# A change to a kernel

A Trainium2 kernel in raw Bass. Each change is traced through the code before it is run; then its result is given, and at the end why.

## The inputs

From the reference program:

~~~python
D_MODEL = 1024
BATCH = 1
SEQ = 512
DEPTH = 2
D_NSA = 512
D_LRU = 512
D_CONV = 512
D_MIX = D_NSA + D_LRU + D_CONV
HEAD_DIM = 64
N_HEADS = D_NSA // HEAD_DIM
N_KV = 2
N_REP = N_HEADS // N_KV
KV_W = N_KV * HEAD_DIM
L_CMP = 32
S_CMP = 16
CMP_HIDDEN = 256
L_SLC = 64
K_SEL = 16
WINDOW = 512
Q_BLOCK = 128
N_BRANCH = 3
ROPE_THETA = 10000.0
LRU_BLOCKS = 8
LRU_BLOCK_W = D_LRU // LRU_BLOCKS
LRU_CONV = 4
LRU_C = 8.0
CONV_K = 31
EPS = 1e-6
NEG = -1e30
FORCE = 1e4
COL_SIZES = (D_NSA, KV_W, KV_W, KV_W, KV_W, KV_W, KV_W, N_HEADS * N_BRANCH,
             D_NSA, D_LRU, D_LRU, D_CONV, D_CONV, D_CONV)
N_IN = D_NSA * 2 + KV_W * 6 + N_HEADS * N_BRANCH + D_LRU * 2 + D_CONV * 3
GRID_W = 64
MEM_LEN = 256
NEG_2 = -1e30
A_HEADS = 8
A_KV_HEADS = 2
B_HEADS = 8
B_KV_HEADS = 2
B_WINDOW = 128
C_HEADS = 8
C_Q_RANK = 256
C_KV_RANK = 128
C_NOPE = 64
C_ROPE = 32
C_V = 64
D_HEADS = 8
D_WIN_R = 8
D_WIN_C = 16
X_HEADS = 4
X_HEAD_DIM = 128
IN_AB = sum(AB_SIZES)
def setup_inputs(seed=0):
    out = dict(first_inputs(seed))
    for name, value in second_inputs(seed + 1).items():
        if name != "x":
            out[name + "_2"] = value
    return out
def setup_inputs(seed=0):
    import zlib
    import numpy as np
    out = dict(_drawn_inputs(seed))
    spreads = {}
    factors = {'norm_g': 3.485,
     'b_gate': 8.0,
     'cmp_pos': 8.0,
     'lru_b_a': 8.0,
     'lru_b_i': 8.0,
     'conv_dw_b': 3.587,
     'conv_ln_g': 6.511,
     'conv_ln_b': 7.163,
     'g_mix_2': 3.475,
     'g_qa_2': 8.0,
     'g_ka_2': 8.0,
     'sink_b_2': 64.0,
     'g_cq_2': 8.0,
     'g_ckv_2': 8.0,
     'rpb_d_2': 6.407,
     'g_xq_2': 7.287,
     'g_mem_2': 4.42}
    for name, (base, spread) in spreads.items():
        noise = np.random.default_rng([zlib.crc32(name.encode()), seed]).standard_normal(out[name].shape)
        drawn = base * np.exp(spread * noise) if base else spread * noise
        out[name] = __import__('jax').numpy.asarray(drawn.astype(out[name].dtype))
    for name, factor in factors.items():
        out[name] = (out[name] * factor).astype(out[name].dtype)
    return out
~~~

## The kernel

This version passes the check below. Parts that the changes do not touch are left out, as marked.

~~~python
from contextlib import ExitStack
import numpy as np
import concourse.bass as bass
from concourse import mybir
F32 = mybir.dt.float32
F32R = mybir.dt.float32r
I32 = mybir.dt.int32
ALU = mybir.AluOpType
ACT = mybir.ActivationFunctionType
AX = mybir.AxisListType
P = 128
T = 512
NT = T // P
D = 1024
DC = D // P
LAYERS = 2
HD = 64
# ... lines 18 to 50 left out
class Strip:
    def __init__(self, part, kind, idx, weight, layer, col, chunks, operand, width=P, cols=T, twice=False, stat=None):
        self.part, self.kind, self.idx, self.weight, self.layer = part, kind, idx, weight, layer
# ... lines 54 to 57 left out
        if kind in HEAD_KINDS:
            first = col - P * idx + HD * idx
# ... lines 60 to 62 left out
        self.at, self.k, self.m, self.w, self.strip = at, k, m, w, strip
        self.whole = strip.whole
        self.pool = not self.whole and not (strip.part[0] in ("XK", "XV") and k)
def plan():
    strips = []
    def add(*a, **k):
        strips.append(Strip(*a, **k))
    for l in range(LAYERS):
        for c in range(4):
            for kind in ("z_lru", "u_lru", "glu_b", "glu_a", "z_conv"):
                add(("A", l), kind, c, "w_in", l, COLS[kind] + P * c, DC, ("h1", l))
        b = [("k_c", 0), ("v_c", 0), ("q", 0), ("c", 0, 0), ("q", 1), ("c", 0, 1), ("q", 2), ("d", 0), ("q", 3), ("c", 1, 0),
             ("k_s", 0), ("c", 1, 1), ("v_s", 0), ("d", 1), ("k_w", 0), ("g", 0), ("v_w", 0),
             ("z_nsa", 0), ("z_nsa", 1), ("z_nsa", 2), ("z_nsa", 3)]
        for kind, *i in b:
# ... lines 78 to 81 left out
            else:
                add(("B", l), kind, i[0], "w_in", l, COLS[kind] + P * i[0], DC, ("h1", l))
        for c in range(4):
            add(("PW", l), "pw2", c, "conv_w_pw2", l, P * c, 4, ("un", l))
        for c in range(DC):
# ... lines 87 to 98 stand in the diff
            for c in range(2):
                add(("DN", 0), "cq", c, "w_in_cd_2", 0, P * c, DC, ("h2", l))
            add(("DN", 0), "ckv", 0, "w_in_cd_2", 0, 256, DC, ("h2", l))
            add(("DN", 0), "krope", 0, "w_in_cd_2", 0, 320, DC, ("h2", l), width=96)
            for half in range(2):
                for kind, col in (("qd", 416), ("kd", 928), ("vd", 1440)):
                    for c in range(2):
                        add(("DN", half), kind, c, "w_in_cd_2", 0, col + P * (2 * half + c), DC, ("h2", l))
            for half in range(2):
                for i in range(4):
                    add(("C", half), "uq", i, "w_uq_2", 0, 96 * (4 * half + i), 2, ("cq",), width=96)
                    add(("C", half), "ukv", i, "w_ukv_2", 0, P * (4 * half + i), 1, ("ckv",))
            for c in range(DC):
                add(("OUT2", l), "resid", c, "w_out_cd_2", 0, P * c, DC, ("mix2", l), stat=("h3", l))
        for c in range(4):
            add(("XK", l), "xk", c, "w_xkv_2", l, P * c, DC, ("mem", l), cols=MEM)
        for c in range(4):
            add(("XV", l), "xv", c, "w_xkv_2", l, 512 + P * c, DC, ("mem", l), cols=MEM)
        for c in range(4):
            add(("XQ", l), "xq", c, "w_xq_2", l, P * c, DC, ("h3", l))
        for c in range(DC):
# ... lines 120 to 128 left out
    at, pieces = 0, []
# ... lines 130 to 166 left out
def build(nc, stream, x_in, mem_in, pos_in, par_in, const_in, extra_in, lruw_in, bias_in, out, counts):
    STRIPS, PIECES, _ = plan()
    new = {}
    first_pass = counts is None
    with ExitStack() as ctx:
# ... lines 172 to 178 left out
        def mark(topic, key=None, by=1):
            seen = new.setdefault(topic, {})
            seen["#"] = seen.get("#", 0) + by
            assert key is None or key not in seen, (topic, key)
            if key is not None:
                seen[key] = seen["#"]
            return sem(topic), by
        def after(topic, key=None):
            if key is None:
                return sem(topic), new[topic]["#"]
            if first_pass:
                return sem(topic), 1
            return sem(topic), counts[topic][key]
# ... lines 192 to 197 left out
        side_hi = sb("side_hi", [P, 11, T], F32R)
        side_lo = sb("side_lo", [P, 11, T], F32R)
# ... lines 200 to 204 left out
        cos_t = sb("cos_t", [P, T])
        sin_t = sb("sin_t", [P, T])
# ... lines 207 to 214 left out
        CONV_W = 4 * (PAD + T)
        conv_area = sb("conv_area", [P, CONV_W + 5 * T])
        u_conv = conv_area[:, 0:CONV_W].rearrange("p (c t) -> p c t", c=4)
        acc = conv_area[:, CONV_W:CONV_W + 4 * T].rearrange("p (c t) -> p c t", c=4)
        TEMP = 11 * T
        temp = sb("temp", [P, TEMP])
        def tmp(i, n=T):
            return temp[:, i * T:i * T + n]
        bank = [ctx.enter_context(nc.psum_tensor(f"bank{i}", [P, T], F32)) for i in range(8)]
        def C(name):
            a, w = CONST_AT[name]
            return consts[:, a:a + w]
# ... lines 227 to 253 left out
        def tiles(part):
            kind = part[0]
            out = []
            def qk(hi, lo, chunk, rows, cols):
                return hi[rows, chunk, cols], lo[rows, chunk, cols]
            if kind == "NSA":
                for j in range(4):
                    for i, br in [(None, 0)] + [(i, br) for i in range(NT) for br in (1, 2)]:
                        for r in range(2):
                            h = j + 4 * r
                            rows = slice(HD * r, HD * r + HD)
                            t = dict(scale=HD ** -0.5, sink=None, size=18, width=HD, y=ybuf[:, j, :], chunks=[j], r=r)
                            if br == 0:
                                qs = [slice(P * b, P * b + P) for b in range(NT)]
                                t.update(q=[qk(side_hi, side_lo, j, rows, q) for q in qs], k=(kc_hi[rows, r, :], kc_lo[rows, r, :]),
                                         nk=NT * CMP_PAD, mask=C("cmp_mask"), pos=r, gate=gates[:, :, 3 * h], cmp=True,
                                         pv=[(vcz[:, b, r, :], q) for b, q in enumerate(qs)])
                            else:
                                qs, nk = slice(P * i, P * i + P), P * (i + 1)
                                t.update(q=qk(side_hi, side_lo, j, rows, qs), k=qk(side_hi, side_lo, 3 + br, rows, slice(0, nk)),
                                         nk=nk, mask=C("causal")[:, 384 - P * i:384 - P * i + nk], pos=2 + 4 * i + 2 * (br - 1) + r,
# ... lines 275 to 280 stand in the diff
                for j in range(len(heads) // 2):
                    for i in range(NT):
                        for r in range(2):
                            h = j + 4 * r if kind in ("A2", "B2") else 2 * j + r
                            qs = slice(P * i, P * i + P)
# ... lines 286 to 293 stand in the diff
                                    a = P * (lo - i + 1)
                                    mask = extra("band")[:, a:a + P * (hi - lo)]
                                    sink = PR("sink", 0, h)
                                    yc = 4 + j
                            elif kind == "C2":
                                rows = slice(0, 96)
                                q = qk(side_hi, side_lo, h, rows, qs)
                                v, kchunk, scale, yc = h, 4 + h, 96 ** -0.5, 2 * half + j
                            else:
                                q = qk(side_hi, side_lo, j, rows, qs)
                                v, kchunk, yc = h, 4 + j, 4 + 2 * half + j
                                mask = bias_t[:, h, 7 - 2 * i:15 - 2 * i, :].rearrange("p a b -> p (a b)")
                            k = qk(side_hi, side_lo, kchunk, rows, ks)
                            nk = ks.stop - ks.start
                            pv = [vz[:, v, ks.start // P + b, :] for b in range(nk // P)]
                            out.append(dict(q=q, k=k, nk=nk, mask=mask, scale=scale, sink=sink, gate=None, pv=pv, cmp=False, r=r,
                                            size=2, pos=r, width=HD, y=ybuf[:, yc, qs], chunks=[yc], qs=slice(0, P), start=True, stop=True))
            else:
                for pair in range(2):
                    for i in range(NT):
                        for r in range(2):
                            h = 2 * pair + r
                            qs = slice(P * i, P * i + P)
# ... lines 317 to 331 left out
        sq, sq_sum = [acc[:, 0, :], acc[:, 1, :]], acc[:, 2, :]
        mem_sq, mem_sq_sum = [tmp(0, MEM), tmp(1, MEM)], tmp(2, MEM)
        u_lru, xc, lr, li, la, gb = tmp(0, T + 3), temp[:, T + 8:2 * T + 8], temp[:, 2 * T + 8:3 * T + 8], \
            temp[:, 3 * T + 8:4 * T + 8], temp[:, 4 * T + 8:5 * T + 8], temp[:, 5 * T + 8:6 * T + 8]
        lruw = temp[:, 6 * T + 8:6 * T + 8 + 8 * P].rearrange("p (c m) -> p c m", c=8)
        raws, raw = [tmp(0), tmp(1), tmp(5), tmp(8)], [tmp(0), tmp(1)]
        rt, rr = tmp(2), tmp(3)
        vraw = [tmp(4), tmp(5)]
# ... lines 340 to 344 left out
        hs, hm, vcb = [tmp(6), tmp(7)], tmp(5), tmp(9)
        krb = tmp(10)
        E = [tmp(i) for i in range(E_RING)]
        PT = [tmp(E_RING + i) for i in range(PT_RING)]
        gbuf = [tmp(0), tmp(1)]
        upb, actf = tmp(2), tmp(3)
        mstd = tmp(5, MEM)
# ... lines 352 to 361 stand in the diff
                return [(C("rot"), "cmp")]
            if s.kind == "uq":
                return [(extra("rotc"), s.idx)]
            if s.kind == "krope":
                return [(extra("rotc"), "krope")]
            return []
        UNITS = []
# ... lines 369 to 373 left out
        PROGRAM = [("tables",)]
        for l in range(LAYERS):
            PROGRAM += [("norm", ("h1", l), "norm_g", l), ("strips", ("A", l)), ("strips", ("B", l)), ("end",),
                        ("attend", ("NSA", l)), ("split", ("mix", l), (7,)), ("strips", ("PW", l))]
            if l == 1:
                PROGRAM += [("tables2", "2d")]
# ... lines 380 to 388 stand in the diff
                    PROGRAM += ([("bias", 1)] if half else []) + [("strips", ("DN", half)), ("end",), ("attend", ("D2", half))]
                for half in range(2):
                    PROGRAM += [("strips", ("C", half)), ("end",)]
                    if half == 1:
                        PROGRAM += [("mem", l)]
                    PROGRAM += [("attend", ("C2", half))]
            PROGRAM += [("split", ("mix2", l), (7,)), ("strips", ("OUT2", l)), ("strips", ("XK", l)), ("strips", ("XV", l)),
                        ("norm", ("h3", l), "g_xq", l), ("strips", ("XQ", l)), ("end",), ("attend", ("X2", l)),
                        ("split", ("mix3", l), (2, 3)), ("strips", ("XO", l)), ("norm", ("h4", l), "g_ffn", l)]
            for half in range(2):
                PROGRAM += [("strips", ("FF", l, half)), ("strips", ("DOWN", l, half))]
                if (l, half) == (0, 0):
                    PROGRAM += [("tables2", "c")]
        PROGRAM += [("final",)]
        FACTOR = {}
        for l in range(LAYERS):
            FACTOR.update({("A", l): ("h1", l), ("AB", 0) if l == 0 else ("DN", 0): ("h2", l), ("XK", l): ("mem", l),
# ... lines 406 to 410 left out
        LAST_USE = {("h2", 0): part_range(STRIPS, ("OUT", 1))[-1], ("h1", 1): part_range(STRIPS, ("OUT", 0))[-1],
                    ("h2", 1): part_range(STRIPS, ("FF", 0, 1))[-1]}
# ... lines 413 to 415 left out
        DEFER = {PROGRAM[i][1] for i in range(len(PROGRAM) - 1) if PROGRAM[i][0] == "strips" and PROGRAM[i + 1][0] == "norm"
                 and PROGRAM[i][1][0] in ("OUT", "XO", "DOWN")}
        BEFORE_ATTENTION = {PROGRAM[i][1] for i in range(len(PROGRAM) - 1) if PROGRAM[i][0] == "strips" and PROGRAM[i + 1][0] == "end"
                            and PROGRAM[i][1][0] != "PW"}
        FOLLOWS = {}
        for i, step in enumerate(PROGRAM):
            if step[0] == "attend":
                FOLLOWS[step[1]] = next(part_range(STRIPS, st[1])[0] for st in PROGRAM[i:] if st[0] == "strips")
        TURNS = [s.n for s in STRIPS if s.kind in ("v_s", "v_w", "v", "vd", "ukv", "xv")]
        for i, n in enumerate(TURNS):
            STRIPS[n].turn = i
        ATT, Y_GROUP, at_tile, at_group = {}, {}, 0, 0
        held = {}
# ... lines 429 to 435 stand in the diff
                    t["bank"] = banks[(at_tile - ts[0]["a"]) % len(banks)]
                    t["held"] = held.get(t["bank"])
                    held[t["bank"]] = at_tile
                    t["first"], t["last"] = t["pos"] == 0, t["pos"] == t["size"] - 1
                    at_tile += 1
                    at_group += t["last"]
                    for c in t["chunks"]:
                        Y_GROUP[family, c] = t["g"]
                ATT[step[1]] = ts
        ENDS = 0
        for i, step in enumerate(PROGRAM):
            if step[0] == "end":
                PROGRAM[i] = ("end", ENDS)
# ... lines 449 to 463 left out
        def mixed_chunk(name, k):
            if name[0] == "mix":
                return (4, 0, 8)[k // 4] + k % 4
            return (k + 4) % 8 if name == ("mix2", 1) else k
        def extras(part):
            ex = {}
            def at(i, *stage):
                ex.setdefault(i, []).append(stage)
            kind = part[0]
            if kind == "NSA":
# ... lines 474 to 477 left out
                for c in range(4):
                    at(14 + c, "ln_centre", l, c)
                    at(37 + c, "ln_scale", l, c)
                    at(72 + c // 2, "ln_silu", l, c)
                    at(74 + c // 2, "ln_split", l, c)
                    at(48 + c, "split", ("mix", l), c)
                at(30, "ln_var", l)
                at(32, "ln_factor", l)
# ... lines 486 to 496 stand in the diff
                at(16, "split", ("mix2", 1), 6)
            elif kind == "X2":
                for k in range(2):
                    at(16 + k, "split", ("mix3", part[1]), k)
            return ex
        LN_MEAN, LN_V, LN_R, LN_T = small[:, 76:80], small[:, 64:68], small[:, 68:72], small[:, 72:76]
        def sums_of(name):
            m, f = name[0] == "mem", name[0] == "first"
            a = 64 + 12 * (m or f)
            n = (MEM if m else T) // P
            if f:
                buf, total = [u_conv[:, 0, PAD:], u_conv[:, 1, PAD:]], u_conv[:, 2, PAD:]
            else:
                buf, total = (mem_sq, mem_sq_sum) if m else (sq, sq_sum)
# ... lines 511 to 518 stand in the diff
                return vraw[s.idx], (2 * s.idx, 2 * s.idx + 1)
# ... lines 520 to 525 stand in the diff
        def head_sums(n):
            k = STRIPS[n].kind
            w = 2 if k in ("qn", "kn") else 1
            a = 88 + 24 * (n % 2)
            return (w, {"cq": 256, "ckv": P}.get(k, HD)) + tuple(small[:, a + 8 * i:a + 8 * i + NT * w] for i in range(3))
        def first_strip(name):
            return next(s.n for s in STRIPS if s.operand == name)
        def ends_norm(s):
            return s.kind in ("qn", "kn", "ckv") or s.kind == "cq" and s.idx == 1
# ... lines 535 to 546 left out
            return small[:, at:at + w], small[:, at + SUMS:at + SUMS + w]
        def pair_rows(t):
            at = T * (t["a"] % E_RING)
            return temp[:, at:at + 2 * T].rearrange("p (r c) -> p r c", r=2)[:, :, 0:NT * CMP_PAD].rearrange("p r (b n) -> p r b n", b=NT)
        def MX(a):
# ... lines 552 to 557 stand in the diff
                return side_hi[:, c, :], side_lo[:, c, :]
            if s.kind == "kd":
                return side_hi[:, 4 + s.idx, :], side_lo[:, 4 + s.idx, :]
            c, a = 4 + s.idx // 2, MEM * (s.idx % 2)
            return side_hi[:, c, a:a + MEM], side_lo[:, c, a:a + MEM]
# ... lines 563 to 601 left out
        def _(pe):
# ... lines 603 to 606 left out
            def factor_sum(name):
# ... lines 608 to 610 left out
                pe.wait_ge(*after("squares_added", (name, DC - 1)))
# ... lines 612 to 627 left out
            def strip(n, fresh, between):
                s = STRIPS[n]
                if n >= 2:
                    pe.wait_ge(*after("strip_taken", n - 2))
# ... lines 632 to 654 left out
            def side(n):
# ... lines 656 to 660 left out
                if s.n in TURNS:
                    src, _ = turn_src(s)
                    pe.wait_ge(*after("strip_taken", n))
# ... lines 664 to 668 left out
                if s.kind == "cmp2" and s.idx == 1:
                    pe.wait_ge(*after("strip_taken", n))
# ... lines 671 to 688 left out
            def rotate(n):
                s = STRIPS[n]
                for u in s.units:
                    rot, _ = UNITS[u]
                    pe.wait_ge(*after("head_normed" if s.kind in ("qn", "kn") else "strip_taken", n))
                    if u >= 1:
                        pe.wait_ge(*after("rope_taken", u - 1))
                    rows = 96 if s.kind in ("uq", "krope") else P
# ... lines 697 to 727 left out
            def attend(part):
# ... lines 729 to 757 left out
                def value(t, b):
# ... lines 759 to 761 left out
                    if t["cmp"]:
                        v, qs = t["pv"][b]
# ... lines 764 to 784 left out
                for i in range(len(ts) + OUT_LAG + 1):
# ... lines 786 to 794 left out
                    for stage in between.get(i, ()):
                        extra_stage(*stage)
            def extra_stage(kind, l, c=None):
                if kind in ("ln_sum", "ln_var"):
                    pe.wait_ge(*after("ln_added" if kind == "ln_sum" else "ln_squares", l))
                    for i in range(NT):
                        ins = pe.matmul(bank[0][:, i:i + 1], u_conv[:, 0, PAD + P * i:PAD + P * i + P], C("ones")[:, 0:1], start=True, stop=True)
                    ins.then_inc(*mark(kind, l))
                elif kind in ("ln_spread", "ln_spread_factor"):
                    pe.wait_ge(*after("ln_mean" if kind == "ln_spread" else "ln_factor", l))
                    f = LN_MEAN if kind == "ln_spread" else LN_R
                    for i in range(NT):
# ... lines 807 to 813 stand in the diff
                pe.wait_ge(*after("part_ended", ("D", k)))
            seen = set()
            for step in PROGRAM:
                kind = step[0]
                if kind == "strips":
                    rng = part_range(STRIPS, step[1])
                    name = FACTOR.get(step[1])
# ... lines 821 to 828 left out
                elif kind == "attend":
                    attend(step[1])
                elif kind == "end":
# ... lines 832 to 836 left out
        def _(act):
# ... lines 838 to 850 left out
            def high(name, k, src, scale=1.0):
                act.activation(operand(name, k)[0], src, ACT.Copy, scale=scale).then_inc(*mark("operand_high", (name, k)))
            def square(name, c, src):
# ... lines 854 to 856 left out
                act.activation(total if c == 0 else buf[c % 2], src, ACT.Square).then_inc(*mark("squares", (name, c)))
            def norm(name, g, l, last):
                if name in LAST_USE:
                    act.wait_ge(*after("weights_used", last_of(LAST_USE[name])))
                for c in range(DC):
# ... lines 862 to 867 left out
                    else:
                        act.wait_ge(*after("strip_taken", SOURCE[name][c]))
# ... lines 870 to 880 left out
            def factor_copy(name):
                _, _, nt, _, _, _, _ = sums_of(name)
                act.wait_ge(*after("factor_spread", name))
                act.activation(mstd if name[0] == "mem" else rstd[:, :], bank[7][:, 0:P * nt], ACT.Copy).then_inc(*mark("factor_in", name))
            def evac(n):
                s = STRIPS[n]
                k = s.kind
                if k in ("z_lru", "z_conv", "z_nsa"):
                    c = s.idx + {"z_nsa": 0, "z_lru": 4, "z_conv": 8}[k]
                    act.wait_ge(*after("strip_taken", n))
                    act.activation(ybuf[:, c, :], ybuf[:, c, :], ACT.Silu).then_inc(*mark("z_silu", n))
                elif k == "glu_b":
                    act.wait_ge(*after("strip_taken", n))
                    act.activation(gb, gb, ACT.Sigmoid).then_inc(*mark("glu_sig", n))
                elif k == "g":
                    act.wait_ge(*after("strip_taken", n))
                    act.activation(gsb, gsb, ACT.Sigmoid, bias=PR("b_gate", s.layer)[0:24, :]).then_inc(*mark("gates_sig", s.layer))
                elif k in ("qn", "kn", "cq", "ckv"):
                    act.wait_ge(*after("strip_taken", n))
# ... lines 900 to 902 left out
                elif k == "cmp1":
                    kv, c = s.idx
                    act.wait_ge(*after("strip_taken", n))
                    act.activation(hid[:, c, :], hid[:, c, :], ACT.Silu).then_inc(*mark("cmp_silu", (s.layer, c)))
                elif k == "pw2":
                    act.wait_ge(*after("strip_taken", n))
                    high(("mix", s.layer), 8 + s.idx, mixed(("mix", s.layer), 8 + s.idx))
                elif k == "resid" and s.stat is not None:
                    act.wait_ge(*after("strip_taken", n))
                    if s.stat == ("h2", 0):
                        x = x_t[:, s.idx, :]
                        square(("first", 0), s.idx, x)
                        act.wait_ge(*after("squares", (("first", 0), s.idx)))
# ... lines 916 to 924 left out
                elif k == "cmp2" and s.idx == 0:
                    act.wait_ge(*after("strip_taken", n))
                    act.activation(kc_hi[:, :, 0:N_CMP], kcr.rearrange("p (g n) -> p g n", g=2), ACT.Copy
                                   ).then_inc(*mark("kc_high", s.layer[0]))
                elif k in ("qd", "kd", "xq", "xk"):
                    act.wait_ge(*after("strip_taken", n))
                    hi, _ = direct(s)
                    act.activation(hi, raw[n % 2][:, 0:s.cols], ACT.Copy).then_inc(*mark("direct_high", n))
                elif k == "ukv":
                    act.wait_ge(*after("strip_taken", n))
                    i = s.idx
                    act.activation(side_hi[0:HD, 4 + i, :], vraw4[0:HD, i, :], ACT.Copy)
                    act.activation(side_hi[HD:96, 4 + i, :], krb[HD:96, :], ACT.Copy).then_inc(*mark("direct_high", n))
                elif k == "gate":
                    act.wait_ge(*after("strip_taken", n))
# ... lines 940 to 960 left out
            def roped(n):
                s = STRIPS[n]
                for u in s.units:
                    dst = UNITS[u][1]
                    if isinstance(dst, int):
                        rows = 96 if s.kind == "uq" else P
                        act.wait_ge(*after("roped", u))
                        act.activation(side_hi[0:rows, dst, :], rr[0:rows, :], ACT.Copy).then_inc(*mark("roped_high", u))
# ... lines 969 to 981 left out
            def attend(part):
# ... lines 983 to 1027 left out
            def split(name, k):
# ... lines 1029 to 1034 left out
            def sines():
                act.wait_ge(*after("angles", 0))
                act.activation(sin_t[:, :], ybuf[:, 2, :], ACT.Sin).then_inc(*mark("sines", 0))
                act.activation(cos_t[:, :], ybuf[:, 3, :], ACT.Sin).then_inc(*mark("sines", 1))
# ... lines 1039 to 1043 left out
            for at, step in enumerate(PROGRAM):
# ... lines 1045 to 1049 left out
                elif kind == "norm":
# ... lines 1051 to 1053 left out
                    norm(step[1], step[2], l, PROGRAM[at - 1][1] if PROGRAM[at - 1][0] == "strips" else None)
                elif kind == "tables2":
                    name = step[1]
                    act.wait_ge(*after("tables2_free", name))
                    if name == "2d":
# ... lines 1059 to 1067 stand in the diff
                elif kind == "mem":
                    l = step[1]
                    act.dma_start(mem_t, mem_in.rearrange("(c p) t -> p c t", p=P)).then_inc(*mark("mem_in", l, 16))
                elif kind == "strips":
                    rng = part_range(STRIPS, step[1])
                    most = last_of(rng[-1]) if step[1] in BEFORE_ATTENTION else len(PIECES)
                    for n in rng:
                        split_to(min(last_of(n + 1), most))
                        if n == rng[0] and step[1] in FACTOR:
# ... lines 1077 to 1079 left out
                            if step[1] == ("DN", 0):
# ... lines 1081 to 1101 left out
        def _(dve):
            state = {"split": 0}
            def settle(ins):
                ins.then_inc(*mark("dve_step"))
                dve.wait_ge(*after("dve_step"))
# ... lines 1107 to 1132 left out
            def norm(name, g, l, last):
# ... lines 1134 to 1142 left out
            def factor(name):
                _, _, nt, at, v, r, t = sums_of(name)
                r1 = sums_of(("first", 0))[5]
                if name == ("h2", 0):
                    factor(("first", 0))
                    dve.wait_ge(*after("factor", ("first", 0)))
# ... lines 1149 to 1165 left out
            def scaled(n, dst, rows=P, factor=None):
                s = STRIPS[n]
                f = rstd if factor is None else factor
                return dve.tensor_tensor(dst, bank[n % 2][0:rows, 0:s.cols], f[0:rows, 0:s.cols], ALU.mult)
            def evac(n):
# ... lines 1171 to 1173 left out
                src = bank[n % 2]
                if k in ("z_lru", "z_conv", "z_nsa"):
                    c = s.idx + {"z_nsa": 0, "z_lru": 4, "z_conv": 8}[k]
                    scaled(n, ybuf[:, c, :]).then_inc(*mark("strip_taken", n))
                elif k == "u_lru":
                    l, c = s.layer, s.idx
                    scaled(n, u_lru[:, LRU_K - 1:]).then_inc(*mark("strip_taken", n))
                    dve.wait_ge(*after("strip_taken", n))
# ... lines 1182 to 1188 left out
                elif k == "glu_b":
                    scaled(n, gb).then_inc(*mark("strip_taken", n))
                elif k == "glu_a":
                    l, c = s.layer, s.idx
                    u = u_conv[:, c, PAD:]
                    scaled(n, u).then_inc(*mark("strip_taken", n))
                    dve.wait_ge(*after("strip_taken", n))
                    dve.wait_ge(*after("glu_sig", n - 1))
                    dve.tensor_tensor(u, u, gb, ALU.mult).then_inc(*mark("glu", (l, c)))
# ... lines 1198 to 1204 stand in the diff
                    scaled(n, turn_src(s)[0]).then_inc(*mark("strip_taken", n))
                elif k == "v_c":
                    scaled(n, vcb).then_inc(*mark("strip_taken", n))
                elif k == "g":
                    scaled(n, gsb, 24).then_inc(*mark("strip_taken", n))
                elif k in ("qn", "kn", "cq", "ckv"):
                    scaled(n, HN(n)).then_inc(*mark("strip_taken", n))
                elif k == "cmp1":
                    dve.tensor_copy(hid[:, s.idx[1], :], src[:, 0:62]).then_inc(*mark("strip_taken", n))
                elif k == "cmp2":
                    l = s.layer[0]
                    if s.idx == 0:
                        dve.tensor_copy(kcr, src[:, 0:62]).then_inc(*mark("strip_taken", n))
# ... lines 1218 to 1224 left out
                    else:
                        dve.tensor_copy(vcr, src[:, 0:62]).then_inc(*mark("strip_taken", n))
                elif k == "pw2":
                    c = 8 + s.idx
                    dve.tensor_tensor(ybuf[:, c, :], src[:, :], ybuf[:, c, :], ALU.mult).then_inc(*mark("strip_taken", n))
                elif k == "resid":
                    dve.tensor_tensor(x_t[:, s.idx, :], src[:, :], x_t[:, s.idx, :], ALU.add).then_inc(*mark("strip_taken", n))
                elif k in ("qd", "kd", "xq", "xk"):
                    f = mstd if k == "xk" else None
                    scaled(n, raw[n % 2][:, 0:s.cols], P, f).then_inc(*mark("strip_taken", n))
# ... lines 1235 to 1237 left out
                elif k == "xv":
                    scaled(n, XV(s.idx), P, mstd).then_inc(*mark("strip_taken", n))
                elif k == "ukv":
                    i = s.idx
                    dve.tensor_copy(vraw4[:, i, :], src[:, :]).then_inc(*mark("strip_taken", n))
# ... lines 1243 to 1245 left out
                elif k == "gate":
                    scaled(n, gbuf[s.idx % 2]).then_inc(*mark("strip_taken", n))
                elif k == "up":
                    scaled(n, upb).then_inc(*mark("strip_taken", n))
                    dve.wait_ge(*after("strip_taken", n))
# ... lines 1251 to 1282 left out
            def side(n):
# ... lines 1284 to 1300 left out
                if n in TURNS:
                    i, heads = s.turn, turn_src(s)[1]
                    dve.wait_ge(*after("v_turned", i))
                    src = bank[4 + i % 2]
                    if heads is None:
                        ins = dve.tensor_copy(vx[:, s.idx, :, :].rearrange("p a b -> p (a b)"), src[:, 0:MEM])
                    else:
                        src = src[:, :].rearrange("p (b d) -> p b d", b=NT)
                        for r, v in enumerate(heads):
                            if v is not None:
                                ins = dve.tensor_copy(vz[:, v, :, :], src[:, :, HD * r:HD * r + HD])
# ... lines 1312 to 1322 left out
                if s.kind == "g":
                    l = s.layer
                    dve.wait_ge(*after("gates_turned", l))
                    settle(dve.tensor_copy(gates[:, :, :].rearrange("p i g -> p (i g)"), bank[6][:, 0:NT * 24]))
                    g0 = gates[:, 0, :].rearrange("p (h b) -> p h b", b=3)[:, :, 0]
                    dve.tensor_scalar(g0, g0, C("cmp_any"), None, ALU.mult)
            def rope(n):
                s = STRIPS[n]
# ... lines 1331 to 1346 stand in the diff
                    if isinstance(dst, int):
                        dve.wait_ge(*after("roped_high", u))
                        settle(dve.tensor_tensor(side_lo[0:rows, dst, :], rr[0:rows, :], side_hi[0:rows, dst, :].bitcast(F32), ALU.subtract))
                    elif dst == "cmp":
                        cmp_blocks(s.layer, 0)
            def later(n):
                if STRIPS[n].kind in ("qn", "kn"):
# ... lines 1354 to 1371 left out
            def cmp_blocks(l, kv):
# ... lines 1373 to 1376 left out
                for g in range(2):
                    for odd in range(2):
                        rows = slice(HD * g, HD * g + HD)
                        src = (rr, vcb)[kv][rows, :].rearrange("p (n k a) -> p k a n", k=8, a=2)
# ... lines 1381 to 1385 left out
            def attend(part):
                ts, between = ATT[part], extras(part)
                def maxed(t):
# ... lines 1389 to 1393 left out
                    if t["cmp"]:
                        dve.tensor_tensor(e, x, t["mask"], ALU.add).then_inc(*mark("maxed", a))
                        if t["r"] == 1:
                            dve.wait_ge(*after("maxed", a))
                            first = t | {"a": a - 1}
                            rows, tops = pair_rows(first), pair_sums(first)[1].rearrange("p (r b) -> p r b", r=2)
# ... lines 1400 to 1412 left out
                def normed(pair):
# ... lines 1414 to 1420 left out
                    if t["cmp"]:
                        rows, parts = pair_rows(t), total.rearrange("p (r b) -> p r b", r=2)
# ... lines 1423 to 1463 left out
            def extra_stage(kind, l, c=None):
# ... lines 1465 to 1469 left out
                elif kind == "ln_centre":
                    dve.wait_ge(*after("ln_spread", l))
                    dve.tensor_tensor(acc[:, c, :], acc[:, c, :], bank[0][:, :], ALU.subtract).then_inc(*mark("ln_centred", (l, c)))
# ... lines 1473 to 1481 left out
                elif kind == "ln_scale":
                    dve.wait_ge(*after("ln_spread_factor", l))
                    dve.tensor_tensor(acc[:, c, :], acc[:, c, :], bank[0][:, :], ALU.mult).then_inc(*mark("ln_scaled", (l, c)))
# ... lines 1485 to 1599 left out
        def _(pool):
            def settle(ins):
                ins.then_inc(*mark("pool_step"))
                pool.wait_ge(*after("pool_step"))
# ... lines 1604 to 1613 left out
            def layer_norm(l):
                pool.wait_ge(*after("conv_taps", l))
                s = [u_conv[:, c, PAD:] for c in range(4)]
                pool.tensor_tensor(s[0], acc[:, 0, :], acc[:, 1, :], ALU.add).then_inc(*mark("ln_pool"))
                pool.tensor_tensor(s[1], acc[:, 2, :], acc[:, 3, :], ALU.add).then_inc(*mark("ln_pool"))
                pool.wait_ge(*after("ln_pool"))
                pool.tensor_tensor(s[0], s[0], s[1], ALU.add).then_inc(*mark("ln_added", l))
                for c in range(4):
                    pool.wait_ge(*after("ln_centred", (l, c)))
                    pool.tensor_tensor(s[c], acc[:, c, :], acc[:, c, :], ALU.mult).then_inc(*mark("ln_pool"))
# ... lines 1624 to 1639 left out
def shape_constants():
    f = np.float32
    d = np.arange(P)
    rot = np.zeros((P, P), f)
# ... lines 1644 to 1648 left out
    named = dict(
        ident=np.eye(P, dtype=f), ones=np.ones((P, P), f), halves=(d[:, None] // HD == d[None, :] // HD).astype(f),
        rot=rot,
# ... lines 1652 to 1674 left out
def pack_weights(a):
    strips, pieces, size = plan()
# ... lines 1677 to 1701 left out
        at, w = PARAM_AT[(name, l)]
        out[:v.shape[0], at:at + w] = v
    for l in range(LAYERS):
        for name, src in (("norm_g", "norm_g"), ("lru_conv_b", "lru_conv_b"), ("lru_b_a", "lru_b_a"), ("lru_b_i", "lru_b_i"),
                          ("dw_b", "conv_dw_b"), ("ln_g", "conv_ln_g"), ("ln_b", "conv_ln_b"), ("g_mix", "g_mix_2"),
                          ("g_xq", "g_xq_2"), ("g_mem", "g_mem_2"), ("g_ffn", "g_ffn_2"), ("lru_lam", "lru_lam")):
# ... lines 1708 to 1759 left out
~~~

## The check

Each version is built for the chip and then run in the instruction-level simulator with its race detector on. The run must end, and the outputs must be finite and agree with the reference within bounds. A version can fail by a data race, a semaphore race, a deadlock, NaN or inf, wrong values, a read of memory that it has not written, or a refusal by the build. The simulator fills memory that was never written with NaN and refuses most reads of bytes that still belong to an earlier tile.

## Change 1, to the kernel above

~~~diff
--- before.py
+++ after.py
@@ -87,12 +87,13 @@
             add(("OUT", l), "resid", c, "w_out", l, P * c, 12, ("mix", l), stat=("h1", l + 1) if l + 1 < LAYERS else ("h2", 0))
     for l in range(LAYERS):
         if l == 0:
+            for m in (1, 0):
+                base = 768 * m
+                add(("AB", 0), "kn" if m == 0 else "kr", 0, "w_in_ab_2", 0, base + 512, DC, ("h2", l))
+                for c in range(4):
+                    add(("AB", 0), "qn" if m == 0 else "qr", c, "w_in_ab_2", 0, base + P * c, DC, ("h2", l))
             for m in range(2):
-                base = 768 * m
-                add(("AB", m), "kn" if m == 0 else "kr", 0, "w_in_ab_2", 0, base + 512, DC, ("h2", l))
-                for c in range(4):
-                    add(("AB", m), "qn" if m == 0 else "qr", c, "w_in_ab_2", 0, base + P * c, DC, ("h2", l))
-                add(("AB", m), "v", 0, "w_in_ab_2", 0, base + 640, DC, ("h2", l))
+                add(("AB", 0), "v", m, "w_in_ab_2", 0, 768 * m + 640, DC, ("h2", l))
             for c in range(DC):
                 add(("OUT2", l), "resid", c, "w_out_ab_2", 0, P * c, DC, ("mix2", l), stat=("h3", l))
         else:
@@ -275,6 +276,8 @@
                                          gate=gates[:, i, 3 * h + br:3 * h + br + 1], cmp=False, qs=qs, start=False, stop=i == NT - 1 and br == 2,
                                          pv=[vz[:, 2 * (br - 1) + r, b, :] for b in range(i + 1)])
                             out.append(t)
+            elif kind == "AB2":
+                out = tiles(("A2", 0)) + tiles(("B2", 0))
             elif kind in ("A2", "B2", "C2", "D2"):
                 half = part[1]
                 heads = range(8) if kind in ("A2", "B2") else range(4)
@@ -286,8 +289,9 @@
                             rows = slice(HD * r, HD * r + HD)
                             ks, mask, sink, scale, yc = slice(0, T), None, None, HD ** -0.5, j
                             if kind in ("A2", "B2"):
-                                q = qk(side_hi, side_lo, j, rows, qs)
-                                v, kchunk = r, 4
+                                first = 0 if kind == "A2" else 5
+                                q = qk(side_hi, side_lo, first + j, rows, qs)
+                                v, kchunk = r + (0 if kind == "A2" else 2), first + 4
                                 if kind == "B2":
                                     lo, hi = max(0, i - 1), min(NT, i + 2)
                                     ks = slice(P * lo, P * hi)
@@ -352,10 +356,12 @@
         def col(i):
             return small[:, i:i + 1]
         def rope_units(s):
-            if s.kind in ("q", "qn", "qr"):
+            if s.kind in ("q", "qn"):
                 return [(C("rot"), s.idx)]
-            if s.kind in ("k_s", "kn", "kr"):
+            if s.kind in ("k_s", "kn"):
                 return [(C("rot"), 4)]
+            if s.kind in ("qr", "kr"):
+                return [(C("rot"), 5 + s.idx if s.kind == "qr" else 9)]
             if s.kind == "k_w":
                 return [(C("rot"), 5)]
             if s.kind == "k_c":
@@ -380,9 +386,8 @@
             PROGRAM += [("strips", ("OUT", l))]
         for l in range(LAYERS):
             if l == 0:
-                PROGRAM += [("norm", ("h2", l), "g_mix", l), ("strips", ("AB", 0)), ("end",), ("mem", l),
-                            ("tables2", "1d"), ("attend", ("A2", 0)), ("strips", ("AB", 1)), ("end",),
-                            ("attend", ("B2", 0))]
+                PROGRAM += [("norm", ("h2", l), "g_mix", l), ("tables2", "1d"), ("strips", ("AB", 0)), ("end",), ("mem", l),
+                            ("attend", ("AB2", 0))]
             else:
                 PROGRAM += [("norm", ("h2", l), "g_mix", l)]
                 for half in range(2):
@@ -429,7 +434,7 @@
         for step in PROGRAM:
             if step[0] == "attend":
                 ts = tiles(step[1])
-                family = {"NSA": ("mix", step[1][1]), "X2": ("mix3", step[1][1]), "A2": ("mix2", 0), "B2": ("mix2", 0)}.get(step[1][0], ("mix2", 1))
+                family = {"NSA": ("mix", step[1][1]), "X2": ("mix3", step[1][1]), "AB2": ("mix2", 0)}.get(step[1][0], ("mix2", 1))
                 for t in ts:
                     t["a"], t["g"] = at_tile, at_group
                     banks = SCORES if step[1][0] == "NSA" and at_tile - ts[0]["a"] < LN_TILES else SCORES + (0,)
@@ -486,11 +491,9 @@
                 at(35, "ln_spread_factor", l)
                 for j in range(3):
                     at(18 * (j + 1) + 9, "split", ("mix", l), 4 + j)
-            elif kind == "B2":
-                for k in range(4):
-                    at(4 + k, "split", ("mix2", 0), k)
-                for j in range(3):
-                    at(8 * (j + 1) + 8, "split", ("mix2", 0), 4 + j)
+            elif kind == "AB2":
+                for k in range(7):
+                    at(8 * (k + 1) + 8, "split", ("mix2", 0), k)
             elif part == ("C2", 1):
                 for k in range(6):
                     at(2 + k, "split", ("mix2", 1), k)
@@ -511,8 +514,10 @@
             return (buf, total, n, 4 * (m or f),
                     small[:, a:a + n], small[:, a + 4:a + 4 + n], small[:, a + 8:a + 8 + n])
         def turn_src(s):
-            if s.kind == "v_s" or s.kind == "v":
+            if s.kind == "v_s" or s.kind == "v" and s.idx == 0:
                 return vraw[0], (0, 1)
+            if s.kind == "v":
+                return tmp(9), (2, 3)
             if s.kind == "v_w":
                 return vraw[1], (2, 3)
             if s.kind == "vd":
@@ -520,6 +525,8 @@
             if s.kind == "ukv":
                 return vraw4[:, s.idx, :], (None, s.idx)
             return XV(s.idx), None
+        def RAW(n):
+            return raws[n % 4] if STRIPS[n].part[0] == "AB" else raw[n % 2]
         def HN(n):
             s = STRIPS[n]
             return raws[n % 4] if s.kind in ("qn", "kn") else LAT(s.kind, s.idx)
@@ -552,6 +559,8 @@
             return col(40 + a % E_RING)
         def score_bank(t):
             return bank[t["bank"]][:, 0:t["nk"]]
+        def tables_of(s):
+            return (acc[:, 0, :], acc[:, 1, :]) if s.kind in ("qr", "kr") else (cos_t, sin_t)
         def direct(s):
             if s.kind in ("qd", "xq"):
                 c = s.idx
@@ -807,7 +816,7 @@
                         ins = pe.matmul(bank[0][:, P * i:P * i + P], f[:, i:i + 1].to_broadcast([P, P]), ident, start=True, stop=True)
                     ins.then_inc(*mark(kind, l))
             def rope_src(s):
-                return raws[s.n % 4] if s.kind in ("qn", "kn") else raw[s.n % 2]
+                return RAW(s.n)
             def pe_end(k):
                 pe.drain().then_inc(*mark("part_ended_pe", ("P", k)))
                 pe.wait_ge(*after("part_ended_act", ("A", k)))
@@ -1059,9 +1068,9 @@
                         for e in ("rotc", "band", "colmask"):
                             a, w = EXTRA_AT[e]
                             act.dma_start(extra(e), extra_in[:, a:a + w]).then_inc(*mark("extra_in", e, 16))
-                    for e, t in (("cos", cos_t), ("sin", sin_t)):
+                    for e, t in (("cos", acc[:, 0, :]), ("sin", acc[:, 1, :])) if name == "1d" else (("cos", cos_t), ("sin", sin_t)):
                         a, w = EXTRA_AT[e + name]
-                        act.dma_start(t[:, :], extra_in[:, a:a + w]).then_inc(*mark("tables_in", (e, name), 16))
+                        act.dma_start(t[:, :], extra_in[:, a:a + w]).then_inc(*mark("tables_in_" + name, e, 16))
                 elif kind == "bias":
                     act.wait_ge(*after("bias_free", step[1]))
                     load_bias(step[1])
@@ -1198,7 +1207,7 @@
                     dve.wait_ge(*after("glu", (l, c)))
                 elif k in ("q", "k_s", "k_w", "k_c", "qr", "kr", "krope"):
                     rows = 96 if k == "krope" else P
-                    scaled(n, raw[n % 2][0:rows, :], rows).then_inc(*mark("strip_taken", n))
+                    scaled(n, RAW(n)[0:rows, :], rows).then_inc(*mark("strip_taken", n))
                 elif k == "uq":
                     dve.tensor_copy(raw[n % 2][0:96, :], src[0:96, :]).then_inc(*mark("strip_taken", n))
                 elif k in ("v_s", "v_w", "v", "vd"):
@@ -1331,16 +1340,17 @@
                 for u in s.units:
                     dst = UNITS[u][1]
                     rows = 96 if s.kind in ("uq", "krope") else P
-                    src = raws[n % 4] if s.kind in ("qn", "kn") else raw[n % 2]
+                    src = RAW(n)
                     dve.wait_ge(*after("rotated", u))
-                    table = {("AB", 0): "2d", ("AB", 1): "1d", ("DN", 0): "c"}.get(s.part)
+                    table = {"qn": "2d", "kn": "2d", "qr": "1d", "kr": "1d", "krope": "c"}.get(s.kind)
+                    cos, sin = tables_of(s)
                     if table is not None:
-                        dve.wait_ge(*after("tables_in", ("sin", table)))
+                        dve.wait_ge(*after("tables_in_" + table, "sin"))
                         if table == "2d":
                             dve.wait_ge(*after("extra_in", "colmask"))
-                    settle(dve.tensor_tensor(rt[0:rows, :], bank[3][0:rows, :], sin_t[0:rows, :], ALU.mult))
+                    settle(dve.tensor_tensor(rt[0:rows, :], bank[3][0:rows, :], sin[0:rows, :], ALU.mult))
                     to = rr if dst != "krope" else krb
-                    dve.tensor_tensor(to[0:rows, :], src[0:rows, :], cos_t[0:rows, :], ALU.mult).then_inc(*mark("rope_taken", u))
+                    dve.tensor_tensor(to[0:rows, :], src[0:rows, :], cos[0:rows, :], ALU.mult).then_inc(*mark("rope_taken", u))
                     dve.wait_ge(*after("rope_taken", u))
                     dve.tensor_tensor(to[0:rows, :], to[0:rows, :], rt[0:rows, :], ALU.add).then_inc(*mark("roped", u))
                     dve.wait_ge(*after("roped", u))
~~~

### Trace

**Step 1. The diff, hunk by hunk.**
1. `plan`: AB becomes one part, ordered kr, qr0-3, kn, qn0-3, v0, v1.
2. `tiles`: new kind "AB2", A2's list followed by B2's.
3. B2 reads q from side chunks 5-8, k from chunk 9, v from vz 2 and 3.
4. `rope_units`: qr goes to 5+idx, kr to 9.
5. PROGRAM: `("tables2", "1d")` moves before the AB strips; a single attend remains.
6. `family` gains AB2.
7. `extras`: splits 0..6 at iterations 16, 24, ..., 64.
8. `turn_src`: v1 uses tmp(9) and heads (2, 3).
9. `RAW`: AB strips use the four `raws`.
10. `tables_of`: qr and kr read acc[0] and acc[1].
11. `rope_src`, evac and `rope` use RAW and the new tables.
12. The ACT DMA puts the 1d tables into acc; the topic becomes `tables_in_<name>`.

**Step 2. Strip order and weights.** Columns for m=1 are 768+512=1280 for kr and 768+128c for qr; for m=0 they are 512 and 128c; v uses 640 and 1408. These are the old columns. `pack_weights` calls the same `plan()`, so packing and consuming reorder together. The part is contiguous, and `("AB", 0)` remains the FACTOR key. No printed line still names `("AB", 1)`.

**Step 3. Side chunks.** `side_hi` and `side_lo` have 11 chunks. qn fills 0-3, kn 4, qr 5-8, kr 9: ten distinct chunks, all inside. The writers are ACT's `side_hi[0:rows, dst, :]` and DVE's `side_lo[0:rows, dst, :]`, with dst from UNITS. B2's readers use `first + j` = 5..8 and `first + 4` = 9; A2's use 0..3 and 4. Writer and reader agree. Could chunks 5-9 hold live data from NSA or an operand? The chunk numbers printed for NSA stop at 5, and earlier attention is followed by PW and OUT strips. Latent operand placement is left out; cq and ckv come only with DN, after these reads.

**Step 4. Raw ring.** With n0 for kr, the slots are n0%4 for kr, then qr0-2 in the next three; qr3 at n0+4 reuses kr's slot. kr's raw is read by PE's rotate and by DVE's cos multiply. The latter follows `dve.wait_ge(*after("rotated", u))`, so passing it also shows that PE has finished reading. Is that rope before evac of n0+4 on DVE? For a kind without a head norm it belongs to the strip's side work, whose exact lag is left out; the old `raw[n % 2]` ring needed it within two strips, so four is looser. qn and kn had distance four already. On the qr3-to-kn boundary, qr's rope precedes the delayed rope in `later`, and UNITS is numbered in strip order. Plain ropes first, delayed ropes after, so PE's `rope_taken, u - 1` chain is not reversed.

**Step 5. v1 in tmp(9).** Other named users include vcb in NSA and the attention rings, neither in the AB strips. No overlap with 9. PE waits `strip_taken, n` before turning, and the attention that rewrites temp comes after "end". DVE copies heads to vz 2 and 3; B2 reads `r + 2`. These slots existed for NSA (`2 * (br - 1) + r` reaches 3).

**Step 6. Table semaphores.** Formerly 2d and 1d shared `tables_in`; now 1d is loaded before kn waits for 2d. Could its increments meet the 2d wait? Topics are now separate. Each has cos at 16 and sin at 32, and the wait key "sin" gives 32, the full sum of both DMAs. The Trainium skill says an intermediate value on a shared DMA semaphore proves nothing about one transfer; here 32 needs all of both. First trip kr waits 1d, a middle trip kn waits 2d and colmask, later krope waits c. This one closes.

**Step 7. Contents of acc[0] and acc[1].** `sq` is acc[0], acc[1]; `sq_sum` is acc[2]. The squares for h2 are written before or in the norm; chunk 7 uses buf[1], chunk 6 buf[0]. The 1d DMA now comes right after this norm, whereas it formerly wrote cos_t after "end". Can it overwrite chunk 7 before its addition? ACT issues it after `act.wait_ge(*after("tables2_free", name))`. The line that marks `tables2_free`, and the adder that marks `squares_added`, are left out. DVE has a `norm(name, g, l, last)` mirroring ACT's; if it adds there and marks the free signal at its tables2 step, order holds. If another engine adds, the printed lines do not prove it. This remains open, with no printed fault. The factor's PE matmul reads only the total, acc[2], so it may run later than the DMA.

**Step 8. End of the tables' life.** The next printed writers of acc[0] and acc[1] are squares for h3 in OUT2. ACT waits `strip_taken` of an OUT2 strip, marked by DVE long after qr's rope passed `rope_taken` and `roped`. The 2d tables stay in cos_t for kn and qn, which come after qr; "c" overwrites them only in FF(0, 0)'s wake. DMA into a [128, 512] slice is an ordinary SBUF destination, and `t[:, :]` on a 2-D slice is valid. The multiply's two SBUF inputs start at partition 0, so no quadrant mismatch arises.

**Step 9. Attention.** A2 and B2 give 4*4*2=32 tiles each, 64 in all. ybuf chunks are 0-3, then 4-7, each 8 tiles. Chunk 0 ends at tile 7 and splits at 16; chunk 3 ends at 31, splits at 40; chunk 6 ends at 55, splits at 64. PE's loop reaches `len(ts) + OUT_LAG`, at least 64. Old B2 put its last at 32 of 32, the same distance from the end. `Y_GROUP["mix2", 0, c]` is keyed by the AB2 family. Chunk 7 stays with the later split. Bank rotation runs across all 64 with `held` updated. Removing AB1 and its "end" removes the rewriting of chunks 0-4 together with the waits that ordered it; nothing rewrites them now.

**Step 10. Deadlock check.** ACT's tables2 wait precedes the AB strips, whose DVE work needs the 1d DMA. The wait needs a free signal from an earlier program step, not from AB. No printed cycle appears. `mem` still follows "end".

**Step 11. Weighing.** No printed line breaks. The riskiest new access is the 1d DMA into acc[0] and acc[1]; `after("tables2_free", name)` gates it on entry, and `after("tables_in_" + table, "sin")` gates its reads. Should the gate not cover the last square addition, a data race would follow. The forecast is that the version passes.

Verdict before the run: it passes the check (chance of passing: 72 in 100).

### Result

The version passed the check. It also gave the right result on a Trainium2 chip.

## Why change 1 passed

A near version failed with a semaphore race:

~~~text
SemaphoreRace: DVE (I-21926) waits for semaphore $163 s_tables_in >= 32, which can be met by Activation (I-16499) (incremented it to 16), Activation (I-16500) (incremented it to 32) and also by Activation (I-16643) (incremented it to 48), Activation (I-16644) (incremented it to 64): on hardware the wait may pass after either.
~~~

From that version to this one:

~~~diff
--- before.py
+++ after.py
@@ -88,5 +88,5 @@
     for l in range(LAYERS):
         if l == 0:
-            for m in range(2):
+            for m in (1, 0):
                 base = 768 * m
                 add(("AB", 0), "kn" if m == 0 else "kr", 0, "w_in_ab_2", 0, base + 512, DC, ("h2", l))
@@ -1071,5 +1071,5 @@
                     for e, t in (("cos", acc[:, 0, :]), ("sin", acc[:, 1, :])) if name == "1d" else (("cos", cos_t), ("sin", sin_t)):
                         a, w = EXTRA_AT[e + name]
-                        act.dma_start(t[:, :], extra_in[:, a:a + w]).then_inc(*mark("tables_in", (e, name), 16))
+                        act.dma_start(t[:, :], extra_in[:, a:a + w]).then_inc(*mark("tables_in_" + name, e, 16))
                 elif kind == "bias":
                     act.wait_ge(*after("bias_free", step[1]))
@@ -1346,5 +1346,5 @@
                     cos, sin = tables_of(s)
                     if table is not None:
-                        dve.wait_ge(*after("tables_in", ("sin", table)))
+                        dve.wait_ge(*after("tables_in_" + table, "sin"))
                         if table == "2d":
                             dve.wait_ge(*after("extra_in", "colmask"))
~~~

The weak point is having two table loads outstanding before the AB ropes. `("tables2", "1d")` now stands ahead of `("strips", ("AB", 0))`, so its two DMAs can add to a semaphore while kn's rope still has to wait for the 2d tables.

The near version kept one topic, `mark("tables_in", (e, name), 16)`. It also listed the kn and qn strips ahead of kr and qr; with separate topics the wait is exact in either order. Its message shows DVE (I-21926) waiting for >= 32, with I-16499 and I-16500 raising the count to 16 and 32, and I-16643 and I-16644 raising it to 48 and 64. The pairs are likely the 2d and the 1d loads, in program order.

The rule is in the message: a wait that later, unordered increments can also meet may pass after either. The Trainium skill's DMA page gives the chip side: increments of DMAs in flight on one semaphore can fill each other's count.

This version uses `mark("tables_in_" + name, e, 16)` and `after("tables_in_" + table, "sin")`. Each topic gets only its own cos and sin, 16 + 16 = 32, so the wait needs all of both loads.

In the kernel before the change the shared topic was safe, likely because the 1d load came after the AB 0 strips and `("end",)`, when the 2d waits were past. The separate buffers, `acc[:, 0, :]` and `acc[:, 1, :]`, keep the 1d data off `cos_t` and `sin_t`.

The trace in hindsight. The forecast was right. Step 6 decided it: it asked whether 1d increments could meet the 2d wait and closed that with separate topics, each at 16 and then 32, which the near version's 16, 32, 48, 64 confirms as the risk.

Step 11 ranked the DMA into acc above the semaphore as the riskiest access; the near run broke at the semaphore.

Step 7 left open whether the last square addition precedes that DMA, because the line marking `tables2_free` is left out; the simulator's pass with its race detector found no race there. Steps 4 and 10 also rested on left-out lines, the rope lag and the source of the free signal. The pass settles them for the simulator; the correct chip result is a separate observation.

To carry over. When a DMA load is moved earlier so that it can overlap another load counted on the same semaphore, check whether its increments can meet a wait meant for the other load, and, if they can, whether each such load has its own semaphore.
